# A change to a kernel

A Trainium2 kernel in Tile for eight cores. Each change is traced through the code before it is run; then its result is given, and at the end why.

## The inputs

From the reference program:

~~~python
D_MODEL = 1024
BATCH = 1
SEQ = 1024
DEPTH = 2
EPS_RMS = 1e-6
EPS_LN = 1e-5
W_CONV = D_MODEL
CONV_K = 31
W_POOL = D_MODEL
POOL_WINDOWS = (2, 4, 8, 16)
POOL_GROUPS = len(POOL_WINDOWS)
POOL_GW = W_POOL // POOL_GROUPS
W_EVEN_IN = 3 * W_CONV + 2 * W_POOL
W_EVEN_MIX = W_CONV + W_POOL
LRU_HEADS = 12
LRU_HD = 128
W_LRU = LRU_HEADS * LRU_HD
LRU_CONV_K = 4
LRU_C = 8.0
N_EVEN = (DEPTH + 1) // 2
N_ODD = DEPTH // 2
kernel_name = "hybrid_conv_pool_rglru_trunk"
_drawn_inputs = setup_float32
def setup_float32(seed: int = 0) -> dict:
    key = jax.random.key(0)
    ks = iter(jax.random.split(key, 32))
    f32 = jnp.float32
    def nrm(shape, scale):
        return jax.random.normal(next(ks), shape, f32) * scale
    x = jax.random.normal(next(ks), (BATCH, SEQ, D_MODEL), f32)
    a0 = jax.random.uniform(next(ks), (N_ODD, W_LRU), f32, 0.9, 0.999)
    s = a0 ** (1.0 / LRU_C)
    lru_lambda = jnp.log(s) - jnp.log1p(-s)
    return {
        "x": x,
        "norm_even": 1.0 + nrm((N_EVEN, D_MODEL), 0.02),
        "w_in_even": nrm((N_EVEN, D_MODEL, W_EVEN_IN), D_MODEL ** -0.5),
        "conv_a_w": nrm((N_EVEN, CONV_K, W_CONV), CONV_K ** -0.5),
        "conv_a_b": nrm((N_EVEN, W_CONV), 0.01),
        "ln_a_g": 1.0 + nrm((N_EVEN, W_CONV), 0.02),
        "ln_a_b": nrm((N_EVEN, W_CONV), 0.01),
        "pool_w": nrm((N_EVEN, POOL_GROUPS, POOL_GW, POOL_GW), POOL_GW ** -0.5),
        "pool_b": nrm((N_EVEN, POOL_GROUPS, POOL_GW), 0.01),
        "pool_scale": 1.0 + nrm((N_EVEN, W_POOL), 0.1),
        "w_out_even": nrm((N_EVEN, W_EVEN_MIX, D_MODEL), W_EVEN_MIX ** -0.5),
        "norm_odd": 1.0 + nrm((N_ODD, D_MODEL), 0.02),
        "w_in_odd": nrm((N_ODD, D_MODEL, 2 * W_LRU), D_MODEL ** -0.5),
        "conv_c_w": nrm((N_ODD, LRU_CONV_K, W_LRU), LRU_CONV_K ** -0.5),
        "conv_c_b": nrm((N_ODD, W_LRU), 0.01),
        "w_rg": nrm((N_ODD, LRU_HEADS, LRU_HD, LRU_HD), LRU_HD ** -0.5),
        "b_rg": nrm((N_ODD, W_LRU), 0.01),
        "w_ig": nrm((N_ODD, LRU_HEADS, LRU_HD, LRU_HD), LRU_HD ** -0.5),
        "b_ig": nrm((N_ODD, W_LRU), 0.01),
        "lru_lambda": lru_lambda,
        "w_out_odd": nrm((N_ODD, W_LRU, D_MODEL), W_LRU ** -0.5),
        "final_norm": 1.0 + nrm((D_MODEL,), 0.02),
    }
def setup_float32(seed=0):
    import zlib
    import numpy as np
    out = dict(_drawn_inputs(seed))
    spreads = {}
    factors = {'norm_even': 4.422,
     'conv_a_b': 8.0,
     'ln_a_g': 8.0,
     'ln_a_b': 32.417,
     'pool_b': 8.0,
     'norm_odd': 6.427,
     'b_rg': 64.0,
     'b_ig': 51.345,
     'final_norm': 7.475,
     'conv_c_b': 8.0}
    for name, (base, spread) in spreads.items():
        noise = np.random.default_rng([zlib.crc32(name.encode()), seed]).standard_normal(out[name].shape)
        drawn = base * np.exp(spread * noise) if base else spread * noise
        out[name] = __import__('jax').numpy.asarray(drawn.astype(out[name].dtype))
    for name, factor in factors.items():
        out[name] = (out[name] * factor).astype(out[name].dtype)
    return out
def setup_inputs():
    return {k: jnp.asarray(v).astype(jnp.bfloat16) for k, v in setup_float32(0).items()}
~~~

## The kernel

This version passes the check below. Lines that stand in the diff are not repeated here, as marked.

~~~python
from contextlib import ExitStack
from concourse import mybir
import concourse.bass as bass
from concourse.masks import make_identity
BF = mybir.dt.bfloat16
F32 = mybir.dt.float32
AF = mybir.ActivationFunctionType
OP = mybir.AluOpType
AX = mybir.AxisListType
GRP = [list(range(8))]
ALL = ("core_a", "core_b", "hbm")
PAIR = ("core_a", "core_b")
def input_shard_spec():
    return {
        "pool_w": (None, PAIR, None, "hbm"),
        "pool_b": (None, PAIR, "hbm"),
        "pool_scale": (None, ALL),
        "conv_c_w": (None, None, PAIR),
        "conv_c_b": (None, PAIR),
        "w_rg": (None, PAIR, None, None),
        "b_rg": (None, PAIR),
        "w_ig": (None, PAIR, None, None),
        "b_ig": (None, PAIR),
        "lru_lambda": (None, PAIR),
    }
def kernel(tc, ins, outs):
    nc = tc.nc
    out = outs[0]
    pid = nc.partition_id()
    g4 = pid // 2
    hs = pid % 2
    x = ins["x"]
    wie, wio = ins["w_in_even"], ins["w_in_odd"]
    with tc.sbuf_pool(name="sb", bufs=1) as sb, tc.sbuf_pool(name="wk", bufs=2) as wk, \
            tc.psum_pool(name="ps", bufs=4) as ps, tc.psum_pool(name="ps2", bufs=2) as ps2, ExitStack() as es:
        st1 = ExitStack()
        s1p = st1.enter_context(tc.sbuf_pool(name="s1p", bufs=2))
        def two(shape, dt, name):
            return [sb.tile(shape, dt, name=f"{name}{c}") for c in range(2)]
        u8 = two([128, 8, 68], BF, "u8")
        r_u = two([128, 8, 64], BF, "r_u")
        r_sg = two([128, 8, 64], BF, "r_sg")
        r_yb = two([128, 8, 64], BF, "r_yb")
        r_h = two([128, 8, 4, 2, 64], BF, "r_h")
        r_yA = two([128, 8, 64], BF, "r_yA")
        r_yB = two([128, 8, 64], BF, "r_yB")
        r_o = two([128, 8, 512], BF, "r_o")
        NV1, NV2 = 42, 48
        vr1 = sb.tile([NV1, 128], BF, name="vr1")
        vr2 = sb.tile([NV2, 128], BF, name="vr2")
        R_NE, R_CAW, R_CAB, R_PB, R_PS = 0, 8, 39, 40, 41
        R_LG, R_LB, R_NO, R_CCW, R_CCB, R_BRG, R_BIG, R_LAM = 0, 8, 16, 24, 36, 39, 42, 45
        w1 = s1p.tile([128, 8, 5, 128], BF, name="w1", bufs=1)
        wv = s1p.tile([128, 8, 256], BF, name="wv", bufs=1)
        pw = s1p.tile([128, 2, 128], BF, name="pw", bufs=1)
        def wcol(eng, dst, w, c0, n):
# ... lines 57 to 98 stand in the diff
        nc.vector.reduce_sum(out=gm[:], in_=idf[:].rearrange("p (g c) -> p g c", c=16), axis=AX.X)
        mkb = sb.tile([128, 16], BF, name="mkb")
        nc.vector.tensor_copy(out=mkb[:], in_=mk[:])
        mk8 = sb.tile([128, 8, 16], F32, name="mk8")
        nc.vector.tensor_copy(out=mk8[:], in_=mk[:].unsqueeze(1).broadcast_to([128, 8, 16]))
        pp = sb.tile([128, 2, 64], F32, name="pp")
        for q in range(2):
            nc.vector.tensor_add(out=pp[:, q, :], in0=idf[:, 0:64], in1=idf[:, 64:128])
        on16 = sb.tile([128, 16], F32, name="on16")
        nc.vector.memset(on16[:], 1.0)
        rc = sb.tile([128, 16], F32, name="rc")
        nc.vector.tensor_tensor_scan(out=rc[:], data0=on16[:], data1=on16[:], initial=0.0, op0=OP.mult, op1=OP.add)
        nc.vector.reciprocal(out=rc[:], in_=rc[:])
        ptab = sb.tile([128, 64], F32, name="ptab")
        for q, w in enumerate((2, 4, 8, 16)):
            nc.vector.tensor_scalar(out=ptab[:, q * 16:(q + 1) * 16], in0=rc[:], scalar1=1.0 / w, scalar2=None, op0=OP.max)
        prc = sb.tile([128, 16], F32, name="prc")
        nc.vector.tensor_copy(out=prc[:], in_=ptab[:, bass.ds(g4 * 16, 16)])
        vps = ps2.tile([128, NV1], BF, name="vps", tag="tp")
        nc.tensor.transpose(out=vps[:], in_=vr1[:], identity=ident[:NV1, :NV1])
        vc1 = sb.tile([128, NV1], F32, name="vc1")
        nc.vector.tensor_copy(out=vc1[:], in_=vps[:])
        vcr = sb.tile([128, 48], BF, name="vcr")
        nc.vector.memset(vcr[:], 0.0)
        for_rev = ps2.tile([128, 31], F32, name="for_rev", tag="tp")
        nc.tensor.matmul(for_rev[:], lhsT=vr1[:], rhs=antib[:NV1, :], start=True, stop=True)
        nc.vector.tensor_scalar(out=vcr[:, 8:39], in0=for_rev[:], scalar1=0.5, scalar2=None, op0=OP.mult)
        mkq = sb.tile([128, 15, 16], BF, name="mkq")
        nc.vector.memset(mkq[:], 0.0)
        nc.vector.tensor_copy(out=mkq[:, 7, :], in_=mk[:])
        rg = sb.tile([128, 8, 48], BF, name="rg")
        nc.vector.tensor_tensor(out=rg[:], in0=vcr[:].unsqueeze(1).broadcast_to([128, 8, 48]), in1=gm[:].unsqueeze(2).broadcast_to([128, 8, 48]), op=OP.mult)
        pw8 = ps2.tile([128, 8, 40], F32, name="pw8", tag="aux")
        for q in range(8):
            nc.tensor.matmul(pw8[:], lhsT=mkq[:, 7 - q:15 - q, :].rearrange("p q c -> p (q c)"), rhs=rg[:, :, 8 - q:48 - q], start=(q == 0), stop=(q == 7))
        w8 = sb.tile([128, 8, 40], BF, name="w8")
        nc.vector.tensor_copy(out=w8[:], in_=pw8[:])
        pbs = sb.tile([128, 1], F32, name="pbs")
        nc.vector.tensor_mul(out=pbs[:], in0=vc1[:, R_PB:R_PB + 1], in1=vc1[:, R_PS:R_PS + 1])
        gmb = sb.tile([128, 8], F32, name="gmb")
        nc.vector.tensor_scalar(out=gmb[:], in0=gm[:], scalar1=vc1[:, R_CAB:R_CAB + 1], scalar2=None, op0=OP.mult)
        pcb = ps2.tile([128, 8], F32, name="pcb", tag="tp")
# ... lines 141 to 151 stand in the diff
            nc.vector.tensor_scalar(out=t[:n], in0=ssq, scalar1=1.0 / 1024, scalar2=eps, op0=OP.mult, op1=OP.add)
# ... lines 153 to 165 stand in the diff
                nc.tensor.transpose(out=tp[:, k, :], in_=xn[:, k * 128:(k + 1) * 128], identity=ident[:])
            o = c * 512 + j * 128
# ... lines 168 to 183 stand in the diff
                tp = ps2.tile([128, 8, 128], BF, name="tp", tag="tp")
                for k in range(8):
                    nc.tensor.transpose(out=tp[:, k, :], in_=wv[:, k, q * 128:(q + 1) * 128], identity=ident[:])
                nc.scalar.copy(out=wvT[:, q, :], in_=tp[:].rearrange("p k t -> p (k t)"))
            for h in range(2):
                p = ps.tile([128, 4, 128], F32, name="pwf", tag="mm")
                for kk in range(4):
                    k = h * 4 + kk
                    for q in range(2):
                        nc.tensor.matmul(p[:, kk, :], lhsT=wvT[:, q, k * 128:(k + 1) * 128], rhs=pw[:, q, :], start=(q == 0), stop=(q == 1))
                nc.vector.tensor_tensor(out=w1[:, h * 4:h * 4 + 4, 4, :], in0=p[:], in1=vc1[:, R_NE + h * 4:R_NE + h * 4 + 4].unsqueeze(2).broadcast_to([128, 4, 128]), op=OP.mult)
        xo = two([128, 512], BF, "xo")
        woe = sb.tile([128, 16, 1024], BF, name="woe")
        w3 = sb.tile([128, 4, 8, 128], BF, name="w3")
        wg = sb.tile([128, 4, 128], BF, name="wg")
        fnr = sb.tile([128, 512], BF, name="fnr")
        nc.vector.memset(u8[0][:, :, 0:4], 0.0)
        zp = s1p.tile([128, 16 + 1024], F32, name="zp", bufs=1)
        nc.vector.memset(zp[:, 0:16], 0.0)
        win = s1p.tile([128, 1024], F32, name="win", bufs=1)
        xrp = two([128, 3 + 1024], BF, "xrp")
        for c in range(2):
            nc.vector.memset(xrp[c][:, 0:3], 0.0)
        s3p = []
        h1 = two([128, 512], F32, "h1")
        def mm512(name="mm"):
            return ps.tile([128, 512], F32, name=name, tag="mm")
        def aux(shape, name):
            return ps2.tile(shape, F32, name=name, tag="aux")
        def proj(lhs, c):
            p = mm512()
            for k in range(8):
                nc.tensor.matmul(p[:], lhsT=lhs(k), rhs=xT[:, k, c * 512:(c + 1) * 512], start=(k == 0), stop=(k == 7))
            return p
        def perm(ap):
            return ap.rearrange("p (b s) -> p s b", s=8)
        def sbv(ap):
            return ap.rearrange("p (s b) -> p s b", s=8)
        with tc.collective(replica_groups=GRP, shared_outs=[t[c][:] for t in (u8, r_u, r_sg, r_yb, r_h, r_yA, r_yB, r_o) for c in range(2)], sems=16) as cc:
            sem = {(n, c): cc.sems[i * 2 + c] for i, n in enumerate(("u8", "u", "sg", "yb", "h", "yA", "yB", "o")) for c in range(2)}
            def a2a(dst, src, key):
                cc.remote_dma_broadcast_einops(dst[:], sbv(src), remote_sem=sem[key], rearrange="R p S b -> S p R b")
            def s1_u(c):
                pg = proj(lambda k: w1[:, k, 1, :], c)
                th = s1p.tile([128, 512], F32, name="th")
                nc.scalar.activation(out=th[:], in_=pg[:], func=AF.Tanh, scale=0.5)
                pa = proj(lambda k: w1[:, k, 0, :], c)
                un = s1p.tile([128, 512], BF, name="un")
                nc.vector.scalar_tensor_tensor(out=un[:], in0=th[:], scalar=1.0, in1=pa[:], op0=OP.add, op1=OP.mult)
                cc.remote_dma_broadcast_einops(u8[c][:, :, 4:68], sbv(un[:]), remote_sem=sem["u8", c], rearrange="R (S c) s b -> S (s c) R b")
            def s1_pool(c):
                csl = slice(c * 512, (c + 1) * 512)
                pz = proj(lambda k: w1[:, k, 4, :], c)
                zc = zp[:, 16 + c * 512:16 + (c + 1) * 512]
                nc.vector.tensor_copy(out=perm(zc), in_=sbv(pz[:]))
                init = 0.0 if c == 0 else win[:, 511:512]
                nc.vector.tensor_tensor_scan(out=win[:, csl], data0=zc, data1=zp[:, bass.ds(16 + c * 512 - (2 << g4), 512)], initial=init, op0=OP.add, op1=OP.subtract)
                dd = s1p.tile([128, 512], F32, name="dd", bufs=1)
                nc.vector.scalar_tensor_tensor(out=dd[:], in0=win[:, csl], scalar=prc[:, 15:16], in1=zc, op0=OP.mult, op1=OP.subtract)
                if c == 0:
                    nc.vector.tensor_mul(out=dd[:, 0:16], in0=win[:, 0:16], in1=prc[:])
                    nc.vector.tensor_sub(out=dd[:, 0:16], in0=dd[:, 0:16], in1=zc[:, 0:16])
                dp = s1p.tile([128, 512], BF, name="dp")
                nc.vector.tensor_scalar(out=sbv(dp[:]), in0=perm(dd[:]), scalar1=vc1[:, R_PS:R_PS + 1], scalar2=pbs[:], op0=OP.mult, op1=OP.add)
                pg = proj(lambda k: w1[:, k, 3, :], c)
                sbg = s1p.tile([128, 512], BF, name="sbg")
                nc.scalar.activation(out=sbg[:], in_=pg[:], func=AF.Silu)
                yb = s1p.tile([128, 512], BF, name="yb")
                nc.vector.tensor_mul(out=yb[:], in0=dp[:], in1=sbg[:])
                a2a(r_yb[c], yb[:], ("yb", c))
            def s1_ag(c):
                pg = proj(lambda k: w1[:, k, 2, :], c)
                sag = s1p.tile([128, 512], BF, name="sag")
                nc.scalar.activation(out=sag[:], in_=pg[:], func=AF.Silu)
                cc.remote_dma_broadcast_einops(r_sg[c][:], sbv(sag[:]), remote_sem=sem["sg", c], rearrange="R (s c) T b -> T (R c) s b", sizes={"s": 8})
            def s1_conv(c):
                cc.wait_inc(sem["u8", c], 16, acquire=[u8[c][:]])
                if c == 1:
                    nc.vector.tensor_copy(out=u8[1][:, :, 0:4], in_=u8[0][:, :, 64:68])
                pc = aux([128, 8, 64], "pc")
                for g in range(8):
                    for j in range(5):
                        nc.tensor.matmul(pc[:, g, :], lhsT=tw[:, g, 8 * j:8 * j + 8, :].rearrange("p a b -> p (a b)"),
                                         rhs=u8[c][:, g, 4 - j:68 - j], start=(j == 0), stop=(j == 4))
                uc = s1p.tile([128, 8, 64], BF, name="uc")
                nc.vector.tensor_tensor(out=uc[:], in0=pc[:], in1=cb8[:].unsqueeze(2).broadcast_to([128, 8, 64]), op=OP.add)
                cc.remote_dma_broadcast_einops(r_u[c][:], uc[:], remote_sem=sem["u", c], rearrange="R (S c) g b -> S (g c) R b")
            def wait(t, key):
                cc.wait_inc(sem[key], 16, acquire=[t[:]])
            yas = {}
            def s2_ln(c):
                wait(r_u[c], ("u", c))
                ru = r_u[c]
                s1 = aux([128, 64], "s1")
                for k in range(8):
                    nc.tensor.matmul(s1[:], lhsT=ones[:], rhs=ru[:, k, :], start=(k == 0), stop=(k == 7))
                um = wk.tile([128, 8, 64], BF, name="um")
                nc.vector.scalar_tensor_tensor(out=um[:], in0=s1[:].unsqueeze(1).broadcast_to([128, 8, 64]), scalar=-1.0 / 1024, in1=ru[:], op0=OP.mult, op1=OP.add)
# ... lines 282 to 288 stand in the diff
                rs = rstd_of(s2[:], 1e-5, 64)
                dgr = wk.tile([64, 64], BF, name="dgr")
# ... lines 291 to 299 stand in the diff
                wait(r_sg[c], ("sg", c))
                nc.vector.tensor_mul(out=ya[:], in0=us[:], in1=r_sg[c][:])
                yas[c] = ya
            def tokmm(blocks):
                po = mm512()
                n = len(blocks)
                for q, (src, wt) in enumerate(blocks):
                    for d in range(2):
                        nc.tensor.matmul(po[64 * d:64 * d + 64, :], lhsT=src, rhs=wt[:, 512 * d:512 * d + 512], start=(q == 0), stop=(q == n - 1))
# ... lines 309 to 315 stand in the diff
            def s2_out(c):
                wait(r_yb[c], ("yb", c))
                po = tokmm([(r_yb[c][:, k, :], woe[:, 8 + k, :]) for k in range(8)] + [(yas[c][:, k, :], woe[:, k, :]) for k in range(8)])
                nc.vector.tensor_add(out=h1[c][:], in0=po[:], in1=xo[c][:])
                rs = tokrstd(h1[c][:])
                hn = wk.tile([128, 512], BF, name="hn")
                nc.vector.tensor_scalar(out=hn[:], in0=h1[c][:], scalar1=rs[:], scalar2=None, op0=OP.mult)
                tp = ps2.tile([128, 4, 128], BF, name="tp", tag="tp")
# ... lines 324 to 385 stand in the diff
                po = tokmm([(r_yA[c][:, r, :], woo[:, 3 * (r // 2) + 2 * (r % 2), :]) for r in range(8)]
                           + [(r_yB[c][:, r, :], woo[:, 3 * (r // 2) + 1, :]) for r in range(0, 8, 2)])
                h2 = s3p[0].tile([128, 512], F32, name="h2")
                nc.vector.tensor_add(out=h2[:], in0=po[:], in1=h1[c][:])
                rs = tokrstd(h2[:])
                hf = s3p[0].tile([128, 512], F32, name="h2f")
                nc.vector.tensor_tensor(out=hf[:], in0=h2[:], in1=fnr[:], op=OP.mult)
                of = s3p[0].tile([128, 512], BF, name="of")
                nc.vector.tensor_scalar(out=of[:], in0=hf[:], scalar1=rs[:], scalar2=None, op0=OP.mult)
                cc.remote_dma_broadcast_einops(r_o[c][:], of[:], remote_sem=sem["o", c], repeat="R p f -> S p R f")
# ... lines 396 to 412 stand in the diff
            for q in (4, 5, 6, 7):
                nc.sync.dma_start(out=woe[:, q * 2:(q + 1) * 2, :], in_=ins["w_out_even"][0, q * 256:(q + 1) * 256, :].rearrange("(k p) n -> p k n", p=128))
            for r in range(8):
                nc.sync.dma_start(out=woe[16 * r:16 * r + 16, 0:8, :], in_=ins["w_out_even"][0, r * 128:(r + 1) * 128, :].rearrange("(s c) n -> c s n", c=16))
            hA = g4 * 384 + hs * 256
            hB = g4 * 384 + 128
            wcol(nc.sync, w3[:, 0], wio, hA, 128)
            wcol(nc.sync, w3[:, 1], wio, hB, 128)
            wcol(nc.sync, w3[:, 2], wio, hA + 1536, 128)
            wcol(nc.sync, w3[:, 3], wio, hB + 1536, 128)
            for q, nm in ((0, "w_rg"), (2, "w_ig")):
                nc.sync.dma_start(out=wg[:, q, :], in_=ins[nm][0, bass.ds(hs * 2, 1)].rearrange("a p n -> p (a n)"))
# ... lines 425 to 434 stand in the diff
            vc2 = sb.tile([128, NV2], F32, name="vc2")
            nc.vector.tensor_copy(out=vc2[:], in_=vps2[:])
            lv = sb.tile([128, 2, 4], F32, name="lv")
            for i, r in enumerate((R_CCB, R_BRG, R_BIG, R_LAM)):
                nc.vector.tensor_copy(out=lv[:, 0, i:i + 1], in_=vc2[:, bass.ds(hs * 2 + r, 1)])
                nc.vector.tensor_copy(out=lv[:, 1, i:i + 1], in_=vc2[:, r + 1:r + 2])
            cw = sb.tile([128, 8], F32, name="cw")
# ... lines 442 to 447 stand in the diff
            al = sb.tile([128, 2], F32, name="al")
            m4s = sb.tile([128, 2], F32, name="m4s")
            nc.vector.tensor_scalar(out=nl[:], in0=lv[:, :, 3], scalar1=-1.0, scalar2=0.0, op0=OP.mult, op1=OP.max)
            nc.vector.tensor_scalar(out=al[:], in0=lv[:, :, 3], scalar1=-1.0, scalar2=None, op0=OP.mult)
            nc.vector.tensor_tensor(out=al[:], in0=al[:], in1=lv[:, :, 3], op=OP.min)
            dc = sb.tile([128, 8, 128], BF, name="dc")
# ... lines 454 to 472 stand in the diff
            woo = s3p[0].tile([128, 12, 1024], BF, name="woo", bufs=1)
            for q in range(6):
                nc.sync.dma_start(out=woo[:, q * 2:(q + 1) * 2, :], in_=ins["w_out_odd"][0, q * 256:(q + 1) * 256, :].rearrange("(k p) n -> p k n", p=128))
            s3(0)
            s3(1)
            s4(0)
            s4(1)
~~~

## The check

Each version is built for the chip and then run in the instruction-level simulator with its race detector on. The run must end, and the outputs must be finite and agree with the reference within bounds. A version can fail by a data race, a semaphore race, a deadlock, NaN or inf, wrong values, a read of memory that it has not written, or a refusal by the build. The simulator fills memory that was never written with NaN and refuses most reads of bytes that still belong to an earlier tile. Tile gives a tile its slot at its first write; tiles of one tag take their slots in the order in which the code first writes them, while other ready work may be reordered; a deadlock over slots is found when the kernel is built.

## Change 1, to the kernel above

~~~diff
--- before.py
+++ after.py
@@ -57,42 +57,46 @@
             return eng.dma_start(out=dst, in_=w[0, :, bass.ds(c0, n)].rearrange("(k p) n -> p k n", p=128))
         def rows(ap):
             return ap.rearrange("(k p) -> k p", p=128)
-        nc.scalar.dma_start(out=vr1[R_NE:R_NE + 8, :], in_=rows(ins["norm_even"][0]))
-        nc.scalar.dma_start(out=vr1[R_CAW:R_CAW + 31, :].rearrange("k (r c) -> k r c", c=16), in_=ins["conv_a_w"][0].rearrange("k (r s c) -> s k r c", r=8, s=8)[bass.ds(pid, 1)].rearrange("a k r c -> (a k) r c"))
+        idf = sb.tile([128, 128], F32, name="idf")
+        make_identity(nc, idf[:])
+        anti = sb.tile([64, 31], F32, name="anti")
+        nc.gpsimd.memset(anti[:], 0.0)
+        nc.gpsimd.affine_select(out=anti[:], in_=anti[:], compare_op=OP.not_equal, fill=1.0, base=-(R_CAW + 30), pattern=[[1, 31]], channel_multiplier=1)
+        nc.gpsimd.dma_start(out=vr1[R_CAW:R_CAW + 31, :].rearrange("k (r c) -> k r c", c=16), in_=ins["conv_a_w"][0].rearrange("k (r s c) -> s k r c", r=8, s=8)[bass.ds(pid, 1)].rearrange("a k r c -> (a k) r c"))
+        nc.gpsimd.dma_start(out=vr1[R_NE:R_NE + 8, :], in_=rows(ins["norm_even"][0]))
         nc.gpsimd.dma_start(out=vr1[R_CAB:R_CAB + 1, :].rearrange("k (r c) -> k r c", c=16), in_=ins["conv_a_b"][0].rearrange("(r s c) -> s r c", r=8, s=8)[bass.ds(pid, 1)])
         nc.gpsimd.dma_start(out=vr1[R_PB:R_PB + 1, :], in_=ins["pool_b"][0, :, :])
         nc.gpsimd.dma_start(out=vr1[R_PS:R_PS + 1, :], in_=ins["pool_scale"][:, :])
+        dum = sb.tile([128, 1], F32, name="dum")
+        nc.vector.memset(dum[:], 0.0)
         xts = {}
         def xload(c, j):
-            t = s1p.tile([128, 1024], BF, name="xt", tag="xt", bufs=4)
+            t = s1p.tile([128, 1024], BF, name="xt", tag="xt", bufs=5)
             nc.sync.dma_start(out=t[:], in_=x[0, c * 512:(c + 1) * 512, :].rearrange("(b s) d -> s b d", s=8)[2 * j:2 * j + 2])
             xts[c, j] = t
         for j in range(4):
             xload(0, j)
         wcol(nc.scalar, w1[:, :, 1, :], wie, pid * 128 + 1024, 128)
+        nc.scalar.activation(out=dum[:], in_=dum[:], func=AF.Silu)
         wcol(nc.sync, w1[:, :, 0, :], wie, pid * 128, 128)
         xload(1, 0)
+        xload(1, 1)
         wcol(nc.sync, wv[:], wie, g4 * 256 + 3072, 256)
-        for j in range(1, 4):
-            xload(1, j)
         nc.sync.dma_start(out=pw[:], in_=ins["pool_w"][0, 0].rearrange("(k p) e -> p k e", p=128))
+        xload(1, 2)
+        xload(1, 3)
         wcol(nc.sync, w1[:, :, 3, :], wie, pid * 128 + 4096, 128)
         wcol(nc.sync, w1[:, :, 2, :], wie, pid * 128 + 2048, 128)
-        idf = sb.tile([128, 128], F32, name="idf")
-        make_identity(nc, idf[:])
         ident = sb.tile([128, 128], BF, name="ident")
         nc.vector.tensor_copy(out=ident[:], in_=idf[:])
-        anti = sb.tile([64, 31], F32, name="anti")
-        nc.gpsimd.memset(anti[:], 0.0)
-        nc.gpsimd.affine_select(out=anti[:], in_=anti[:], compare_op=OP.not_equal, fill=1.0, base=-(R_CAW + 30), pattern=[[1, 31]], channel_multiplier=1)
         antib = sb.tile([64, 31], BF, name="antib")
         nc.vector.tensor_copy(out=antib[:], in_=anti[:])
         ones = sb.tile([128, 128], BF, name="ones")
         nc.vector.memset(ones[:], 1.0)
         mhalf = sb.tile([128, 1], F32, name="mhalf")
         nc.vector.memset(mhalf[:], -0.5)
-        lnh = sb.tile([128, 1], F32, name="lnh")
-        nc.vector.memset(lnh[:], -0.6931471805599453)
+        phalf = sb.tile([128, 1], F32, name="phalf")
+        nc.vector.memset(phalf[:], 0.5)
         mk = sb.tile([128, 16], F32, name="mk")
         nc.vector.reduce_sum(out=mk[:], in_=idf[:].rearrange("p (q c) -> p c q", c=16), axis=AX.X)
         gm = sb.tile([128, 8], F32, name="gm")
@@ -141,11 +145,9 @@
         nc.tensor.matmul(pcb[:], lhsT=mk8[:].rearrange("p q c -> p (q c)"), rhs=gmb[:], start=True, stop=True)
         cb8 = sb.tile([128, 8], F32, name="cb8")
         nc.vector.tensor_copy(out=cb8[:], in_=pcb[:])
-        def fold(eng, dst, k):
-            if eng is nc.gpsimd:
-                eng.tensor_scalar(out=dst, in0=dst, scalar1=vc1[:, R_NE + k:R_NE + k + 1], scalar2=1.0, op0=OP.mult, op1=OP.mult)
-            else:
-                eng.tensor_scalar(out=dst, in0=dst, scalar1=vc1[:, R_NE + k:R_NE + k + 1], scalar2=None, op0=OP.mult)
+        def fold(q):
+            for k in range(8):
+                nc.vector.tensor_scalar(out=w1[:, k, q:q + 2, :], in0=w1[:, k, q:q + 2, :], scalar1=vc1[:, R_NE + k:R_NE + k + 1], scalar2=None, op0=OP.mult)
         def rstd_of(ssq, eps, n=128):
             t = wk.tile([128, 1], F32, name="rs_t", bufs=4)
             r = wk.tile([128, 1], F32, name="rs", bufs=4)
@@ -153,13 +155,13 @@
             nc.gpsimd.tensor_tensor(out=r[:n], in0=t[:n], in1=mhalf[:n], op=OP.pow)
             return r
         xT = s1p.tile([128, 8, 1024], BF, name="xT", bufs=1)
-        junk = sb.tile([128, 1024], BF, name="junk")
+        junk = sb.tile([128, 512], BF, name="junk")
         def prep(c, j):
             xt = xts[c, j]
             ssq = wk.tile([128, 1], F32, name="ssq", bufs=4)
-            nc.scalar.activation(out=junk[:], in_=xt[:], func=AF.Square, accum_out=ssq[:])
+            xn = s1p.tile([128, 1024], BF, name="xn", bufs=3)
+            nc.scalar.activation(out=xn[:], in_=xt[:], func=AF.Square, accum_out=ssq[:])
             rs = rstd_of(ssq[:], 1e-6)
-            xn = s1p.tile([128, 1024], BF, name="xn")
             nc.vector.tensor_scalar(out=xn[:], in0=xt[:], scalar1=rs[:], scalar2=None, op0=OP.mult)
             tp = ps2.tile([128, 8, 128], BF, name="tp", tag="tp")
             for k in range(8):
@@ -168,16 +170,12 @@
             nc.vector.tensor_copy(out=xT[:, :, o:o + 128], in_=tp[:])
         for j in range(4):
             prep(0, j)
-            if j == 0:
-                for k in range(8):
-                    fold(nc.vector, w1[:, k, 1, :], k)
-            if j == 1:
-                for k in range(8):
-                    fold(nc.vector, w1[:, k, 0, :], k)
+        fold(0)
         tw = s1p.tile([128, 8, 40, 16], BF, name="tw", bufs=1)
-        for h in range(2):
-            nc.gpsimd.tensor_tensor(out=tw[:, 4 * h:4 * h + 4], in0=w8[:, 4 * h:4 * h + 4].unsqueeze(3).broadcast_to([128, 4, 40, 16]),
-                                    in1=mkb[:].unsqueeze(1).unsqueeze(1).broadcast_to([128, 4, 40, 16]), op=OP.mult)
+        for g in range(8):
+            eng = nc.vector if g in (2, 5, 7) else nc.gpsimd
+            eng.tensor_tensor(out=tw[:, g], in0=w8[:, g].unsqueeze(2).broadcast_to([128, 40, 16]),
+                              in1=mkb[:].unsqueeze(1).broadcast_to([128, 40, 16]), op=OP.mult)
         wvT = s1p.tile([128, 2, 1024], BF, name="wvT", bufs=1)
         def wfold():
             for q in range(2):
@@ -282,7 +280,7 @@
                 sq = wk.tile([128, 8, 64], BF, name="sq")
                 nc.vector.tensor_mul(out=sq[:], in0=um[:], in1=um[:])
                 umg = wk.tile([128, 8, 64], BF, name="umg")
-                nc.gpsimd.tensor_tensor(out=umg[:], in0=um[:], in1=vc2[:, R_LG:R_LG + 8].unsqueeze(2).broadcast_to([128, 8, 64]), op=OP.mult)
+                nc.vector.tensor_tensor(out=umg[:], in0=um[:], in1=gmat[:, 0], op=OP.mult)
                 s2 = aux([64, 1], "s2")
                 for k in range(8):
                     nc.tensor.matmul(s2[:], lhsT=sq[:, k, :], rhs=ones[:, 0:1], start=(k == 0), stop=(k == 7))
@@ -291,9 +289,9 @@
                 nc.vector.tensor_scalar(out=dgr[:], in0=ident[:64, :64], scalar1=rs[:64], scalar2=None, op0=OP.mult)
                 rb = aux([128, 64], "rb")
                 nc.tensor.matmul(rb[:], lhsT=ones[:64, :], rhs=dgr[:], start=True, stop=True)
-                w = wk.tile([128, 8, 64], F32, name="lnw")
+                w = wk.tile([128, 8, 64], BF, name="lnw")
                 nc.vector.tensor_tensor(out=w[:], in0=umg[:], in1=rb[:].unsqueeze(1).broadcast_to([128, 8, 64]), op=OP.mult)
-                nc.vector.tensor_tensor(out=w[:], in0=w[:], in1=vc2[:, R_LB:R_LB + 8].unsqueeze(2).broadcast_to([128, 8, 64]), op=OP.add)
+                nc.vector.tensor_tensor(out=w[:], in0=w[:], in1=gmat[:, 1], op=OP.add)
                 us = wk.tile([128, 8, 64], BF, name="us")
                 nc.scalar.activation(out=us[:], in_=w[:], func=AF.Silu)
                 ya = wk.tile([128, 8, 64], BF, name="ya")
@@ -309,7 +307,7 @@
                 return po
             def tokrstd(h):
                 ss = wk.tile([128, 1], F32, name="ss", bufs=2)
-                nc.scalar.activation(out=junk[:, 0:512], in_=h, func=AF.Square, accum_out=ss[:])
+                nc.scalar.activation(out=junk[:], in_=h, func=AF.Square, accum_out=ss[:])
                 pss = aux([128, 1], "pss")
                 nc.tensor.matmul(pss[:], lhsT=pp[:].rearrange("p q t -> p (q t)"), rhs=ss[:], start=True, stop=True)
                 return rstd_of(pss[:], 1e-6)
@@ -324,62 +322,68 @@
                 for k in range(4):
                     nc.tensor.transpose(out=tp[:, k, :], in_=hn[:, k * 128:(k + 1) * 128], identity=ident[:])
                 hnT = wk.tile([128, 512], BF, name="hnT")
-                nc.vector.tensor_copy(out=hnT[:], in_=tp[:].rearrange("p k t -> p (k t)"))
+                nc.vector.tensor_tensor(out=hnT[:].rearrange("p (k d t) -> p k d t", k=4, d=2), in0=tp[:].rearrange("p k (d t) -> p k d t", d=2),
+                                        in1=vc2[:, R_NO:R_NO + 8].rearrange("p (d k) -> p k d", d=2).unsqueeze(3).broadcast_to([128, 4, 2, 64]), op=OP.mult)
                 cc.remote_dma_broadcast_einops(r_h[c][:].rearrange("p r k d t -> p r (k d t)"), hnT[:], remote_sem=sem["h", c], repeat="R p f -> S p R f")
             def proj3(m, c):
                 p = mm512()
                 for k in range(8):
                     nc.tensor.matmul(p[:], lhsT=w3[:, m, k, :], rhs=r_h[c][:, :, k % 4, k // 4, :], start=(k == 0), stop=(k == 7))
                 return p
-            def s3_head(c, m):
-                csl = slice(c * 512, (c + 1) * 512)
-                p = proj3(m, c)
-                nc.vector.tensor_copy(out=perm(xrp[m][:, 3 + c * 512:3 + (c + 1) * 512]), in_=sbv(p[:]))
-                pc = aux([128, 512], "pc")
-                for k in range(4):
-                    nc.tensor.matmul(pc[:], lhsT=dc[:, m * 4 + k, :], rhs=xrp[m][:, k + c * 512:k + c * 512 + 512], start=(k == 0), stop=(k == 3))
-                xc = s3p[0].tile([128, 512], BF, name="xc")
-                nc.vector.tensor_scalar(out=xc[:], in0=pc[:], scalar1=lv[:, m, 0:1], scalar2=None, op0=OP.add)
-                tt = []
-                for q in range(2):
-                    pr = aux([128, 512], "pr")
-                    nc.tensor.matmul(pr[:], lhsT=wg[:, 2 * q + m, :], rhs=xc[:], start=True, stop=True)
-                    t = s3p[0].tile([128, 512], F32 if q == 0 else BF, name=f"t{q}", bufs=3)
-                    nc.scalar.activation(out=t[:], in_=pr[:], func=AF.Tanh, scale=0.5, bias=hb[:, m, q:q + 1])
-                    tt.append(t)
-                p = proj3(2 + m, c)
-                sgt = s3p[0].tile([128, 512], BF, name="sgt", bufs=3)
-                nc.scalar.activation(out=sgt[:], in_=p[:], func=AF.Silu)
-                ix = s3p[0].tile([128, 512], BF, name="ix", bufs=3)
-                nc.vector.scalar_tensor_tensor(out=ix[:], in0=tt[1][:], scalar=1.0, in1=xc[:], op0=OP.add, op1=OP.mult)
-                return tt[0], ix, sgt
-            def s3_tail(c, m, tr, ix, sgt):
-                csl = slice(c * 512, (c + 1) * 512)
-                a = s3p[0].tile([128, 512], F32, name="a", bufs=3)
-                nc.scalar.activation(out=a[:], in_=tr[:], func=AF.Exp, scale=m4s[:, m:m + 1], bias=m4s[:, m:m + 1])
-                a2 = s3p[0].tile([128, 512], F32, name="a2")
-                nc.gpsimd.tensor_tensor(out=a2[:], in0=a[:], in1=a[:], op=OP.mult)
-                nc.scalar.activation(out=a2[:], in_=a2[:], func=AF.Ln, scale=-0.9999998, bias=1.0)
-                ml = s3p[0].tile([128, 512], BF, name="ml")
-                nc.scalar.activation(out=ml[:], in_=a2[:], func=AF.Exp, scale=0.5, bias=lnh[:])
-                bt = s3p[0].tile([128, 512], BF, name="bt")
-                nc.vector.tensor_mul(out=bt[:], in0=ix[:], in1=ml[:])
-                init = 0.0 if c == 0 else hst[m][:]
-                hf = s3p[0].tile([128, 512], F32, name="hf", bufs=3)
-                nc.vector.tensor_tensor_scan(out=hf[:], data0=a[:], data1=bt[:], initial=init, op0=OP.mult, op1=OP.add)
-                if c == 0:
-                    nc.vector.tensor_copy(out=hst[m][:], in_=hf[:, 511:512])
-                yo = s3p[0].tile([128, 512], BF, name="yo")
-                nc.vector.tensor_tensor(out=sbv(yo[:]), in0=perm(hf[:]), in1=sbv(sgt[:]), op=OP.mult)
-                if m == 0:
-                    a2a(r_yA[c], yo[:], ("yA", c))
-                else:
-                    a2a(r_yB[c], yo[:], ("yB", c))
+            def s3t(shape, dt, name, bufs=2):
+                return s3p[0].tile(shape, dt, name=name, bufs=bufs)
             def s3(c):
                 wait(r_h[c], ("h", c))
-                st = [s3_head(c, m) for m in range(2)]
+                o = c * 512
+                px = [proj3(m, c) for m in range(2)]
+                xcs, ixs, trs, sgs, avs, mls = [], [], [], [], [], []
                 for m in range(2):
-                    s3_tail(c, m, *st[m])
+                    nc.vector.tensor_copy(out=perm(xrp[m][:, 3 + o:3 + o + 512]), in_=sbv(px[m][:]))
+                    pc = aux([128, 512], "pc")
+                    for k in range(4):
+                        nc.tensor.matmul(pc[:], lhsT=dc[:, m * 4 + k, :], rhs=xrp[m][:, k + o:k + o + 512], start=(k == 0), stop=(k == 3))
+                    xc = s3t([128, 512], BF, "xc")
+                    nc.scalar.activation(out=xc[:], in_=pc[:], func=AF.Identity, bias=lv[:, m, 0:1])
+                    xcs.append(xc)
+                for m in range(2):
+                    pr = aux([128, 512], "pr")
+                    nc.tensor.matmul(pr[:], lhsT=wg[:, m, :], rhs=xcs[m][:], start=True, stop=True)
+                    tr = s3t([128, 512], F32, "tr")
+                    nc.scalar.activation(out=tr[:], in_=pr[:], func=AF.Tanh, scale=0.5, bias=hb[:, m, 0:1])
+                    a2 = s3t([128, 512], F32, "a2")
+                    nc.scalar.activation(out=a2[:], in_=tr[:], func=AF.Exp, scale=m8s[:, m:m + 1], bias=m8s[:, m:m + 1])
+                    nc.vector.tensor_scalar(out=a2[:], in0=a2[:], scalar1=-0.0625 * 0.9999998, scalar2=0.0625, op0=OP.mult, op1=OP.add)
+                    ml = s3t([128, 512], BF, "ml")
+                    nc.gpsimd.tensor_tensor(out=ml[:], in0=a2[:], in1=phalf[:].broadcast_to([128, 512]), op=OP.pow)
+                    a = s3t([128, 512], F32, "a")
+                    nc.scalar.activation(out=a[:], in_=tr[:], func=AF.Exp, scale=m4s[:, m:m + 1], bias=m4s[:, m:m + 1])
+                    pi = aux([128, 512], "pi")
+                    nc.tensor.matmul(pi[:], lhsT=wg[:, 2 + m, :], rhs=xcs[m][:], start=True, stop=True)
+                    ti = s3t([128, 512], BF, "ti")
+                    nc.scalar.activation(out=ti[:], in_=pi[:], func=AF.Tanh, scale=0.5, bias=hb[:, m, 1:2])
+                    ix = s3t([128, 512], BF, "ix")
+                    nc.vector.scalar_tensor_tensor(out=ix[:], in0=ti[:], scalar=1.0, in1=xcs[m][:], op0=OP.add, op1=OP.mult)
+                    avs.append(a)
+                    mls.append(ml)
+                    ixs.append(ix)
+                pg = [proj3(2 + m, c) for m in range(2)]
+                for m in range(2):
+                    tg = s3t([128, 512], BF, "tg")
+                    nc.scalar.activation(out=tg[:], in_=pg[m][:], func=AF.Tanh, scale=0.5)
+                    sg = s3t([128, 512], BF, "sg")
+                    nc.vector.scalar_tensor_tensor(out=sg[:], in0=tg[:], scalar=1.0, in1=pg[m][:], op0=OP.add, op1=OP.mult)
+                    sgs.append(sg)
+                for m in range(2):
+                    bt = s3t([128, 512], BF, "bt")
+                    nc.vector.tensor_mul(out=bt[:], in0=ixs[m][:], in1=mls[m][:])
+                    init = 0.0 if c == 0 else hst[m][:]
+                    hf = s3t([128, 512], F32, "hf")
+                    nc.vector.tensor_tensor_scan(out=hf[:], data0=avs[m][:], data1=bt[:], initial=init, op0=OP.mult, op1=OP.add)
+                    if c == 0:
+                        nc.vector.tensor_copy(out=hst[m][:], in_=hf[:, 511:512])
+                    yo = s3t([128, 512], BF, "yo")
+                    nc.vector.tensor_tensor(out=sbv(yo[:]), in0=perm(hf[:]), in1=sbv(sgs[m][:]), op=OP.mult)
+                    a2a((r_yA, r_yB)[m][c], yo[:], (("yA", "yB")[m], c))
             def s4(c):
                 wait(r_yA[c], ("yA", c))
                 wait(r_yB[c], ("yB", c))
@@ -396,17 +400,18 @@
                 wait(r_o[c], ("o", c))
                 for d, eng in ((0, nc.sync), (1, nc.scalar)):
                     eng.dma_start(out=out[0, c * 512:(c + 1) * 512, d * 512:(d + 1) * 512].rearrange("(b r) f -> b r f", r=8), in_=r_o[c][64 * d:64 * d + 64, :, :])
+            s1_u(0)
+            for j in range(4):
+                prep(1, j)
+            s1_u(1)
             wfold()
-            s1_u(0)
-            for q in (2, 3):
-                for k in range(8):
-                    fold(nc.gpsimd, w1[:, k, 5 - q, :], k)
-            nc.gpsimd.dma_start(out=vr2[R_LG:R_LG + 8, :].rearrange("k (r c) -> k r c", c=16), in_=ins["ln_a_g"][0].rearrange("(r s c) -> s r c", r=8, s=8))
-            nc.gpsimd.dma_start(out=vr2[R_LB:R_LB + 8, :].rearrange("k (r c) -> k r c", c=16), in_=ins["ln_a_b"][0].rearrange("(r s c) -> s r c", r=8, s=8))
-            nc.gpsimd.dma_start(out=vr2[R_NO:R_NO + 8, :], in_=rows(ins["norm_odd"][0]))
+            fold(2)
+            nc.sync.dma_start(out=vr2[R_LG:R_LG + 8, :].rearrange("k (r c) -> k r c", c=16), in_=ins["ln_a_g"][0].rearrange("(r s c) -> s r c", r=8, s=8))
+            nc.sync.dma_start(out=vr2[R_LB:R_LB + 8, :].rearrange("k (r c) -> k r c", c=16), in_=ins["ln_a_b"][0].rearrange("(r s c) -> s r c", r=8, s=8))
+            nc.sync.dma_start(out=vr2[R_NO:R_NO + 8, :], in_=rows(ins["norm_odd"][0]))
             for r, nm in ((R_CCB, "conv_c_b"), (R_BRG, "b_rg"), (R_BIG, "b_ig"), (R_LAM, "lru_lambda")):
-                nc.gpsimd.dma_start(out=vr2[r:r + 3, :], in_=rows(ins[nm][0]))
-            nc.gpsimd.dma_start(out=vr2[R_CCW:R_CCW + 12, :], in_=ins["conv_c_w"][0].rearrange("k (h p) -> (k h) p", p=128))
+                nc.sync.dma_start(out=vr2[r:r + 3, :], in_=rows(ins[nm][0]))
+            nc.sync.dma_start(out=vr2[R_CCW:R_CCW + 12, :], in_=ins["conv_c_w"][0].rearrange("k (h p) -> (k h) p", p=128))
             for c in range(2):
                 for d in range(2):
                     nc.sync.dma_start(out=xo[c][64 * d:64 * d + 64, :], in_=x[0, c * 512:(c + 1) * 512, d * 512:(d + 1) * 512].rearrange("(b s) f -> s b f", s=8)[bass.ds(pid, 1)].rearrange("a b f -> (a b) f"))
@@ -425,10 +430,8 @@
                 nc.sync.dma_start(out=wg[:, q + 1, :], in_=ins[nm][0, 1])
             for d in range(2):
                 nc.sync.dma_start(out=fnr[64 * d:64 * d + 64, :], in_=ins["final_norm"][None, 512 * d:512 * d + 512].broadcast_to([64, 512]))
+            s1_conv(0)
             s1_pool(0)
-            for j in range(4):
-                prep(1, j)
-            s1_conv(0)
             s1_ag(0)
             vps2 = ps2.tile([128, NV2], BF, name="vps2", tag="tp")
             nc.tensor.transpose(out=vps2[:], in_=vr2[:], identity=ident[:NV2, :NV2])
@@ -442,6 +445,9 @@
             for k in range(4):
                 nc.vector.tensor_copy(out=cw[:, k:k + 1], in_=vc2[:, bass.ds(hs * 2 + (R_CCW + 3 * k), 1)])
                 nc.vector.tensor_copy(out=cw[:, 4 + k:5 + k], in_=vc2[:, R_CCW + 3 * k + 1:R_CCW + 3 * k + 2])
+            gmat = sb.tile([128, 2, 8, 64], BF, name="gmat")
+            for q, r in enumerate((R_LG, R_LB)):
+                nc.vector.tensor_copy(out=gmat[:, q], in_=vc2[:, r:r + 8].unsqueeze(2).broadcast_to([128, 8, 64]))
             hb = sb.tile([128, 2, 2], F32, name="hb")
             nc.vector.tensor_scalar(out=hb[:], in0=lv[:, :, 1:3], scalar1=0.5, scalar2=None, op0=OP.mult)
             nl = sb.tile([128, 2], F32, name="nl")
@@ -454,19 +460,18 @@
             for k in range(8):
                 nc.vector.tensor_scalar(out=dc[:, k, :], in0=ident[:], scalar1=cw[:, k:k + 1], scalar2=None, op0=OP.mult)
             hst = [sb.tile([128, 1], F32, name=f"hst{m}") for m in range(2)]
-            s1_u(1)
+            s1_conv(1)
+            s2_ln(0)
             s1_pool(1)
-            s2_ln(0)
-            s1_conv(1)
             s1_ag(1)
-            for m in range(4):
-                nc.gpsimd.tensor_tensor(out=w3[:, m], in0=w3[:, m], in1=vc2[:, R_NO:R_NO + 8].unsqueeze(2).broadcast_to([128, 8, 128]), op=OP.mult)
             s2_out(0)
             s2_ln(1)
             nc.scalar.activation(out=al[:], in_=al[:], func=AF.Exp)
             nc.scalar.activation(out=al[:], in_=al[:], func=AF.Ln, bias=1.0)
             nc.vector.tensor_add(out=m4s[:], in0=al[:], in1=nl[:])
             nc.vector.tensor_scalar(out=m4s[:], in0=m4s[:], scalar1=-4.0, scalar2=None, op0=OP.mult)
+            m8s = sb.tile([128, 2], F32, name="m8s")
+            nc.vector.tensor_scalar(out=m8s[:], in0=m4s[:], scalar1=2.0, scalar2=None, op0=OP.mult)
             s2_out(1)
             st1.close()
             s3p.append(es.enter_context(tc.sbuf_pool(name="s3p", bufs=2, reuse_waits="tile")))
~~~

### Trace

1. Hunks in order.
 - Setup: `idf`, `anti` move up. `vr1` loads move to gpsimd. New `dum`. Tag "xt" goes 4 to 5 bufs and the sync loads are reordered. `lnh` becomes `phalf`.
 - `fold(q)` scales two w1 slots at once.
 - `junk` shrinks to 512 columns. `xn` takes the Square output and gets bufs=3.
 - `tw` is built per g on two engines.
 - s2_ln: `gmat` replaces vc2 broadcasts; `lnw` becomes bf16.
 - s2_out: norm_odd is applied in `hnT`; the w3 scaling is removed.
 - s3 is rewritten with tags xc, tr, a2, ml, a, ti, ix, tg, sg, bt, hf, yo; PSUM tags "mm" and "aux".
 - Schedule: s1_u(1) and prep(1,j) come early; s1_conv(0) precedes s1_pool(0); s1_conv(1) precedes s2_ln(0). `vr2` loads move to sync. New `gmat`, `m8s`.

2. Loads. Eight "xt" tiles are written over five slots. `xload(0,0..3)` and `xload(1,0)` fill them, and `xload(1,1)` needs slot 0 back from `prep(0,0)`. That needs xt(0,0) and `ident`, neither behind `xload(1,1)` on the sync queue. `xload(1,2)` and `xload(1,3)` wait likewise on prep(0,1) and prep(0,2). No cycle.

3. Fold coverage. `fold(0)` writes `w1[:, k, 0:2, :]`, used by s1_u. `fold(2)` writes 2:4, used by s1_ag and s1_pool. Slot 4 gets R_NE inside wfold. Each slot is scaled once, before its first proj in code order.

4. prep. `xn` gets the squares, then `nc.vector.tensor_scalar(out=xn[:], in0=xt[:], scalar1=rs[:]...` overwrites it. rs depends on ssq from the same activation, so these writes are ordered. `junk[:]` is now [128,512], matching h in tokrstd.

5. tw. `w8[:, g].unsqueeze(2)` gives [128,40,16], `mkb[:].unsqueeze(1)` the same. All are SBUF operands, legal on gpsimd and vector; g=0..7 fills every slice before s1_conv.

6. Does norm_odd keep its index? h1 holds feature 512*d+f on partitions 64*d+t. Transposed block k therefore holds feature 512*d+128*k+p, which is norm row 4*d+k. `rearrange("p (d k) -> p k d", d=2)` picks R_NO+4*d+k. proj3 reads `r_h[c][:, :, k % 4, k // 4, :]` against w3 row k: k=0 is (0,0), k=5 is (1,1), k=7 is (3,1). The scale is applied once.

7. Gate algebra. Formerly ml = 0.5*sqrt(1-a²) and the gate was silu. Now a2 = exp(m8s*(tr+1)) = a², then 0.0625 - 0.0625*0.9999998*a2, power 0.5: 0.25*sqrt. sg = (tanh(p/2)+1)*p = 2*silu(p). The scan and its `hst` carry are linear, so h halves and the product is unchanged. At a2=1 the base is about 1e-8, positive. `phalf` is memset to 0.5 before use, and gpsimd takes only SBUF operands there. `m8s` is written before s2_out(1) and s3.

8. Order of waits. s1_conv(0) waits on u8 sent by s1_u(0), s1_conv(1) on s1_u(1), s2_ln(0) on r_u and r_sg from s1_conv(0) and s1_ag(0); s2_out(0) waits on yb sent by s1_pool(0). Every sender stands earlier. `gmat` is written after vc2 and before s2_ln(0). Columns u8[0] 0:4 are memset, and u8[1] 0:4 are copied in s1_conv(1).

9. PSUM. "mm" has 4 banks; "tp" and "aux" have 2 each: 8 of 8. In s3, px holds two mm and pg two; aux tiles pc, pr, pi are consumed in turn. vector reads one PSUM operand (`pg[m]`) with `tg` in SBUF. This fits.

10. SBUF: does the larger s1p still fit? st1 closes only after s2_out(1), so sb, wk and s1p are live together. All tiles are printed; bytes per partition, small tiles padded to 32 B.
 - sb shared buffers: u8 2176; r_u, r_sg, r_yb, r_yA, r_yB 5*2048=10240; r_h 16384; r_o 16384: 45184.
 - sb setup: vr1, vr2 512; idf 512, anti 128, dum 32, ident 256, antib 64, ones 256, mhalf and phalf 64, mk 64, gm and mkb 64, mk8 512, pp 512, on16 and rc 128, ptab 256, prc 64, vc1 192, vcr 96, mkq 480, rg 768, w8 640, pbs, gmb, cb8 96, junk 1024: 6720.
 - sb weights: xo 2048, woe 32768, w3 8192, wg 1024, fnr 1024, xrp 4160, h1 4096: 53312.
 - sb late: vc2 192, gmat 2048, dc 2048, lv, cw, hb, nl, al, m4s, m8s 224, hst 64: 4576.
 - sb total 109792.
 - wk: um, sq, umg, lnw, us, ya 6*2048=12288; dgr 256; hn 2048; hnT 2048; rs_t, rs, ssq, ss 448: 17088.
 - s1p: w1 10240, wv 4096, pw 512, xt 10240, xn 6144, xT 16384, tw 10240, wvT 4096, zp 4160, win 4096, th 4096, and un, dd, dp, sbg, yb, sag, uc 7*2048=14336: 88640.
 - Sum 109792+17088+88640 = 215520.

11. Against the limit. The Trainium skill's SBUF page gives 224 KiB active less 16 KiB descriptor scratch, about 208 KiB, which is 212992 bytes. The sum is 2528 over. Without small-tile padding it drops by about 754 to 214766, still 1774 over. The earlier version: xt -2048, xn -2048, gmat -2048, junk +1024, lnw +2048, and dum and m8s -64, giving 212384, which is 608 under. That agrees with its passing. The page's figure is approximate, so some doubt stays.

12. s3p after the close: woo 24576, nine 2048 tags and six 4096 tags: 67584, less than the s1p it replaces. The overflow lies in the first phase only.

13. Weighing. Values, order, slots and PSUM all closed on printed lines. The one finding is the SBUF total: `bufs=5` on xt, `bufs=3` on xn and `gmat` add 6144 bytes, while junk and lnw give back 3072. The margin was 608. Allocation precedes any run, so this is met first, on every schedule. The forecast is a refusal for lack of space, with the exact usable size the main uncertainty.

Verdict before the run: the build refuses it (chance of passing: 36 in 100).

### Result

The version was refused by the build.

~~~text
ValueError: Not enough space for pool "s1p" with 86.5625 kb per partition, max_allocated=0 in MemoryType.SB. There was 83.9375 kb per partition left
Pool allocated at kernel.py:42
~~~

## Trying a fix

Steps 10 and 11 found it: their 88640 bytes for `s1p` are exactly the message's 86.5625 kb. Only 83.9375 kb is left, so 2688 bytes are missing. Sharing slots among the short-lived `s2_ln` tiles supplies 4096 and keeps the larger `xt`, `xn` and `gmat`.

~~~diff
--- before.py
+++ after.py
@@ -276,7 +276,7 @@
                 for k in range(8):
                     nc.tensor.matmul(s1[:], lhsT=ones[:], rhs=ru[:, k, :], start=(k == 0), stop=(k == 7))
-                um = wk.tile([128, 8, 64], BF, name="um")
+                um = wk.tile([128, 8, 64], BF, name="um", tag="lnx")
                 nc.vector.scalar_tensor_tensor(out=um[:], in0=s1[:].unsqueeze(1).broadcast_to([128, 8, 64]), scalar=-1.0 / 1024, in1=ru[:], op0=OP.mult, op1=OP.add)
-                sq = wk.tile([128, 8, 64], BF, name="sq")
+                sq = wk.tile([128, 8, 64], BF, name="sq", tag="lny")
                 nc.vector.tensor_mul(out=sq[:], in0=um[:], in1=um[:])
                 umg = wk.tile([128, 8, 64], BF, name="umg")
@@ -290,8 +290,8 @@
                 rb = aux([128, 64], "rb")
                 nc.tensor.matmul(rb[:], lhsT=ones[:64, :], rhs=dgr[:], start=True, stop=True)
-                w = wk.tile([128, 8, 64], BF, name="lnw")
+                w = wk.tile([128, 8, 64], BF, name="lnw", tag="lny")
                 nc.vector.tensor_tensor(out=w[:], in0=umg[:], in1=rb[:].unsqueeze(1).broadcast_to([128, 8, 64]), op=OP.mult)
                 nc.vector.tensor_tensor(out=w[:], in0=w[:], in1=gmat[:, 1], op=OP.add)
-                us = wk.tile([128, 8, 64], BF, name="us")
+                us = wk.tile([128, 8, 64], BF, name="us", tag="lnx")
                 nc.scalar.activation(out=us[:], in_=w[:], func=AF.Silu)
                 ya = wk.tile([128, 8, 64], BF, name="ya")
~~~

Two `wk` tags of two 1024-byte slots disappear, so `s1p` fits with 1408 bytes to spare. The new slot waits form no cycle: `um` and `sq` end at local reads before `us` and `lnw` of the same `c` are finished with, and nothing in `s2_ln(0)` needs `s2_ln(1)`. `s3p` is smaller than `s1p`. The remaining risk is a fault in the rewritten `s3` or the new schedule that the refusal hid. Chance of passing: 85 in 100.

The patched version passed the check.

The run confirms that the pools now fit and that the rest of the change passes; the patched version was not run on a chip. The patch cures the shortage and keeps `bufs=5`, `bufs=3` and `gmat`. It gives up some overlap: the second `um` and `sq` may wait for the slots of the first, and each is first written after the first `us` or `lnw`. The 1408 bytes to spare are arithmetic, not a printed measurement.

## Why change 1 failed

The rule that decides, borne out by the message, is that pools alive together must fit in one partition. `sb`, `wk` and `s1p` are, because `st1.close()` comes only after `s2_out(1)`. The Trainium skill's SBUF page gives about 208 KiB usable.

Before the change a small margin protected these lines, about 448 bytes by inference. The net growth, with the padded `dum` and `m8s`, is 3136.

On a chip. The build refuses this version, so no program exists and nothing reaches a chip.

The trace in hindsight. Step 10 decided it; its `s1p` total matches the message, and its `sb` (109792) and `wk` (17088) totals stand on recount.

Step 11 is slightly off. "2528 over" should be 2688. "608 under" for the earlier version becomes 448 by the same arithmetic. The unpadded "1774 over" also rests on the 212992 limit; the message's 85952 bytes left, added to the trace's `sb` and `wk` totals, make 212832. Step 13 repeats the wrong margin in "The margin was 608". The printed lines do not show where the 160 bytes go.

The refusal came at pool allocation, so it tested neither values nor ordering. The patched version passed with those lines otherwise unchanged, which agrees with steps 2 to 9.

To carry over. When a change raises `bufs` or adds tiles while several pools are live together, add up every pool per partition in bytes and compare the net growth with the margin of the version before.
